# A change to a kernel

A Trainium2 kernel in raw Bass. Each change is traced through the code before it is run; then its result is given, and at the end why.

## The inputs

From the reference program:

~~~python
D_MODEL = 2048
BATCH = 1
SEQ = 256
DEPTH = 2
N_MIXERS = 2
PLE_DIM = 256
CONV_K = 31
FFN_CONV_K = 3
D_FF = 5632
DIFF_HEAD_DIM = 128
DIFF_HEADS = D_MODEL // (2 * DIFF_HEAD_DIM)
Q_BLOCK = 128
N_CONV_LAYERS = (DEPTH + 1) // 2
N_ATTN_LAYERS = DEPTH // 2
RMS_EPS = 1e-6
LN_EPS = 1e-5
MASK_VALUE = -1e30
kernel_name = "hybrid_conformer_conv_diff_attn_convffn"
_drawn_inputs = setup_inputs
def setup_inputs(seed: int = 0) -> dict:
    key = jax.random.key(seed)
    ks = jax.random.split(key, 32)
    D, F, dh = D_MODEL, D_FF, DIFF_HEAD_DIM
    na, nb = N_CONV_LAYERS, N_ATTN_LAYERS
    nrm = lambda k, shape, s: jax.random.normal(k, shape, jnp.float32) * s
    gain = lambda k, shape: 1.0 + 0.05 * jax.random.normal(k, shape, jnp.float32)
    return {
        "x": nrm(ks[0], (BATCH, SEQ, D), 1.0),
        "p": nrm(ks[1], (DEPTH, BATCH, SEQ, PLE_DIM), 1.0),
        "pre_mix_g": gain(ks[2], (DEPTH, D)),
        "post_mix_g": gain(ks[3], (DEPTH, D)),
        "conv_w_pw1": nrm(ks[4], (na, D, 2 * D), D ** -0.5),
        "conv_b_pw1": nrm(ks[5], (na, 2 * D), 0.02),
        "conv_w_dw": nrm(ks[6], (na, CONV_K, D), CONV_K ** -0.5),
        "conv_b_dw": nrm(ks[7], (na, D), 0.02),
        "conv_ln_g": gain(ks[8], (na, D)),
        "conv_ln_b": nrm(ks[9], (na, D), 0.02),
        "conv_w_pw2": nrm(ks[10], (na, D, D), D ** -0.5),
        "conv_b_pw2": nrm(ks[11], (na, D), 0.02),
        "attn_w_qkv": nrm(ks[12], (nb, D, 3 * D), D ** -0.5),
        "attn_lambda_q1": nrm(ks[13], (nb, dh), 0.1),
        "attn_lambda_k1": nrm(ks[14], (nb, dh), 0.1),
        "attn_lambda_q2": nrm(ks[15], (nb, dh), 0.1),
        "attn_lambda_k2": nrm(ks[16], (nb, dh), 0.1),
        "attn_subln_g": gain(ks[17], (nb, 2 * dh)),
        "attn_w_o": nrm(ks[18], (nb, D, D), D ** -0.5),
        "pre_ffn_g": gain(ks[19], (DEPTH, D)),
        "post_ffn_g": gain(ks[20], (DEPTH, D)),
        "ffn_w_in": nrm(ks[21], (DEPTH, D, 2 * F), D ** -0.5),
        "ffn_w_dw": nrm(ks[22], (DEPTH, FFN_CONV_K, 2 * F), FFN_CONV_K ** -0.5),
        "ffn_w_out": nrm(ks[23], (DEPTH, F, D), F ** -0.5),
        "ple_pre_g": gain(ks[24], (DEPTH, D)),
        "ple_w_gate": nrm(ks[25], (DEPTH, D, D), D ** -0.5),
        "ple_b_gate": nrm(ks[26], (DEPTH, D), 0.02),
        "ple_w_proj": nrm(ks[27], (DEPTH, PLE_DIM, D), PLE_DIM ** -0.5),
        "ple_post_g": gain(ks[28], (DEPTH, D)),
    }
def setup_inputs(seed=0):
    import zlib
    import numpy as np
    out = dict(_drawn_inputs(seed))
    spreads = {}
    factors = {'attn_lambda_q1': 64.0,
     'attn_lambda_k1': 54.752,
     'attn_subln_g': 2.691,
     'ple_pre_g': 4.48,
     'ple_b_gate': 24.143,
     'attn_lambda_q2': 6.281,
     'attn_lambda_k2': 6.853}
    for name, (base, spread) in spreads.items():
        noise = np.random.default_rng([zlib.crc32(name.encode()), seed]).standard_normal(out[name].shape)
        drawn = base * np.exp(spread * noise) if base else spread * noise
        out[name] = __import__('jax').numpy.asarray(drawn.astype(out[name].dtype))
    for name, factor in factors.items():
        out[name] = (out[name] * factor).astype(out[name].dtype)
    return out
~~~

## The kernel

This version passes the check below. Parts that the changes do not touch are left out, as marked.

~~~python
import math
from contextlib import ExitStack
import concourse.bass as bass
from concourse import mybir
F32 = mybir.dt.float32
F32R = mybir.dt.float32r
ALU = mybir.AluOpType
ACT = mybir.ActivationFunctionType
AX_X = mybir.AxisListType.X
P = 128
RING = 4
UNIT_KT = 2
# ... lines 13 to 17 left out
class Tally:
# ... lines 19 to 23 left out
    def value(self):
        return self.n if self.loop is None else self.loop[0] * self.loop[1] + self.n
# ... lines 26 to 31 left out
def plus(i, per, k):
    return k if i is None else i * per + k
def trunk(nc, t, out):
# ... lines 35 to 43 left out
    KT = D // P
# ... lines 45 to 47 left out
    UPC = KT // UNIT_KT
# ... lines 49 to 61 left out
    place, UNITS = {}, 0
    for name, units in (("pw2", NC * UPC),
# ... lines 64 to 66 left out
        place[name] = UNITS
# ... lines 68 to 70 left out
    for name in place:
        stage = name.rstrip("01")
        if name == "pw2" or stage in ("down", "gate", "proj", "gates", "v", "wo"):
# ... lines 74 to 76 left out
    ADD = {"mix0": 0, "ffn0": 1, "ple0": 2, "mix1": 3, "ffn1": 4, "ple1": 5}
    LEFT = {"ln": 0, "ffn0": 1, "ple0": 2, "mix1": 3, "attn": 4, "ffn1": 5, "ple1": 6}
    HNORM = {"mix0": 0, "ffn0": 1, "ple0": 2, "mix1": 3, "ffn1": 4, "ple1": 5}
# ... lines 80 to 185 left out
    with ctx:
        def sem(name):
            return ctx.enter_context(nc.semaphore(name))
        ps = ctx.enter_context(nc.psum_tensor("ps", [P, 8, UNIT_N], F32))
# ... lines 190 to 194 left out
        units_used = sem("units_used")
# ... lines 196 to 254 left out
        biased = sem("biased")
# ... lines 256 to 312 left out
        def _(sp):
# ... lines 314 to 317 left out
            def token_stage(name, w, units, chunks_per_loop=1):
                wv = w.rearrange("(k p) n -> p k n", p=P)
                with sp.Fori(0, w.shape[1] // (UNIT_N * chunks_per_loop)) as i:
                    for n in range(chunks_per_loop * units):
                        cc, j = divmod(n, units)
                        u = place[name] + n
                        columns = bass.ds(i * (chunks_per_loop * UNIT_N) + cc * UNIT_N, UNIT_N)
                        load(i, chunks_per_loop * units, u,
                             [(raw[:, u % RING, q], wv[:, UNIT_KT * j + q, columns]) for q in range(UNIT_KT)])
# ... lines 327 to 355 left out
            for units, c in (((), 0), ((0,), 1), ((1, 2), 2), ((3, 4), 3), (range(5, CH_GLU * UPC), None)):
                for u in units:
                    load_glu(u)
                if c is not None:
# ... lines 360 to 370 left out
            for layer in range(DEPTH):
                if layer == 1:
                    feature_stage("qk", t["attn_w_qkv"][0], 3, CH_QK)
                    token_stage("v", t["attn_w_qkv"][0, :, 2 * D:3 * D], UPC)
                    token_stage("wo", t["attn_w_o"][0], UPC)
                feature_stage(f"up{layer}", t["ffn_w_in"][layer], 2, CH_FFN)
                token_stage(f"down{layer}", t["ffn_w_out"][layer], FUPC, 2)
# ... lines 378 to 382 left out
                token_stage(f"gates{layer}", t["ple_w_gate"][layer][:, UNIT_N:], UPC)
# ... lines 384 to 449 left out
        def _(act):
            act.sem_inc(stats_done, 1)
            act.sem_inc(hstats_done, 1)
            def split(i, per, first, n):
                for u in range(first, first + n):
                    act.wait_ge(landed[u % RING], plus(i, 32 * per // RING, 32 * (u // RING + 1)))
                    act.wait_ge(units_used, plus(i, per, slot_free(u)))
                    nc.scalar.copy(w_hi[:, u % RING], raw[:, u % RING]).then_inc(hi_split, 1)
            def chunk(i, per, first, post, tail=0, done=0):
                n = UPC - max(tail, 1)
                split(i, per, first + RING + done, n - done)
# ... lines 461 to 464 left out
            def h_squares(norm, add=None, pieces=range(PIECES)):
                for n in pieces:
                    c, half, columns = piece(n)
                    if add is None:
# ... lines 469 to 489 left out
                split(None, 0, first + RING, 2)
                h_squares(left, add, range(PIECES // 2, PIECES))
                split(None, 0, first + RING + 2, 2)
            def keep_rstd(n, bank=6):
                act.wait_ge(spread, n)
                nc.scalar.copy(rstd_all[:], ps[:, bank, 0:T]).then_inc(rstd_all_ready, 1)
            def keep_columns(some):
                for g in some:
                    _, rows, of, first = groups[g]
                    act.wait_ge(cols_turned, g + 1 if g < 2 else len(groups))
                    dst = {"cols": cols, "conv": wconv}[of]
                    bank, at = column_bank(g)
                    nc.scalar.copy(dst[:, first:first + rows], ps[:, bank, at:at + rows]).then_inc(cols_ready, 1)
            keep_columns(range(1))
            h_squares("mix0", pieces=range(PIECES - HALVES))
            keep_columns(range(1, 2))
            h_squares("mix0", pieces=range(PIECES - HALVES, PIECES))
            keep_rstd(1, 4)
            keep_columns(range(2, len(groups)))
            act.wait_ge(cols_ready, len(groups))
            def gate_of(p):
                c, q = divmod(p, 2)
                if c:
                    wait_pair(act, p)
                    act.wait_ge(glu_done, p - 1)
                    source = ps[:, 4 * (c % 2) + 2 + q, 0:T]
                else:
                    act.wait_ge(glu_scaled, p + 1)
                    source = glu[:, 2 + q]
                nc.scalar.activation(glu_gate[:, q], source, ACT.Sigmoid, bias=col("conv_b_pw1", KT + p)).then_inc(gates_ready, 1)
            def square(p):
                if p < 2:
                    act.wait_ge(v_shifted, 1)
                else:
                    act.wait_ge(v_done, p + 1)
                nc.scalar.activation(vq[:, p, 1], vq[:, p, 0], ACT.Square).then_inc(squared, 1)
            def first_taps(p):
                act.wait_ge(glu_done, p + 1)
                if p >= 2:
                    act.wait_ge(v_done, p - 1)
                for n in range(2 * ACT_PAIRS):
                    k, a = divmod(n, 2)
                    if n == 1 and p >= 2:
                        continue
                    if p and k and a == 0:
                        act.wait_ge(products_added, (ACT_PAIRS - 1) * (p - 1) + (k - 1 or ACT_PAIRS - 1))
                    ins = nc.scalar.activation(acc2[:, p % 2, a] if k == 0 else products[:, k - 1, a], u_ext[:, p, n:n + T],
                                               ACT.Identity if n == 0 else ACT.Copy, scale=wconv[:, n * KT + p:n * KT + p + 1],
                                               bias=col("conv_b_dw", p) if n == 0 else 0.0)
                    if k and a == 1:
                        ins.then_inc(products_made, 1)
                        if p == PAIRS - 1 and k == 2:
                            square(p - 1)
                    if k == 0 and a == (p < 2):
                        ins.then_inc(accs_begun, 1)
            for p in range(PAIRS):
                gate_of(p)
                first_taps(p)
                if p == 2:
                    square(0)
                    square(1)
                    for n in range(PE_TAPS):
                        nc.scalar.activation(tap_diag[:, n], ident[:], ACT.Copy,
                                             scale=wconv[:, (CK - PE_TAPS + n) * KT + PAIRS - 1:(CK - PE_TAPS + n) * KT + PAIRS]).then_inc(diags_made, 1)
                if p == 1:
                    act.wait_ge(shift_made, 1)
                    nc.scalar.copy(nshift[:], ps[:, 0, 0:T]).then_inc(shift_ready, 1)
                if 3 <= p < PAIRS - 1:
                    square(p - 1)
                if p == PAIRS - 3:
                    act.wait_ge(glu_used, CH_GLU * UPC - 2 * UPC + 6)
                    split(None, 0, 0, 1)
            square(PAIRS - 1)
            nc.scalar.activation(h_sink[:, 0:1], glu_gate[:, 0, 0:1], ACT.Silu).then_inc(silu_loaded, 1)
            act.wait_ge(glu_used, CH_GLU * UPC)
            split(None, 0, 1, RING - 1)
            for g in range(KT // 2):
                act.wait_ge(scaled, g + 1)
                for kt in range(2 * g, 2 * g + 2):
                    nc.scalar.activation(vq[:, kt, 0], vq[:, kt, 0], ACT.Silu, bias=col("conv_ln_b", kt),
# ... lines 570 to 575 stand in the diff
                    def made(half):
                        if biases:
                            act.wait_ge(biased, c * HALVES + (half + 1))
                        else:
                            wait_chunk(act, name, c, half, plus(i, UPC, used(end)))
                    y_squares(c * HALVES + PIECES * ADD[add], lambda half: ps[:, c * HALVES + half], c, made)
                peeled = int(done > 0)
                if done:
# ... lines 584 to 590 stand in the diff
                    keep_rstd(4)
                    def qk_chunk(i, c, s, last):
                        per, first = 2 * UPC, place["qk"] + UPC * (c if i is None else s)
                        split(i, per, first + 2 * RING, RING)
                        act.wait_ge(units_used, plus(i, per, used(first + UPC)))
                        nc.scalar.copy(qk[:, c], ps[:, 4 * s:4 * s + 4, T:2 * T]).then_inc(low_copied, 1)
                        if not last:
                            split(i, per, first + UPC + RING, RING)
                    with act.Fori(0, CH_QK // 2 - 1) as i:
                        for s in range(2):
                            qk_chunk(i, i * 2 + s, s, False)
                    act.wait_ge(lam_sums, 2)
                    nc.scalar.activation(lam[:, 2:4], lam[:, 0:2], ACT.Exp).then_inc(lam_exps, 1)
                    qk_chunk(None, CH_QK - 2, 0, False)
                    qk_chunk(None, CH_QK - 1, 1, True)
                    def exponentials(b):
                        n = P * (b % 2 + 1)
                        act.wait_ge(max_ready, b + 1)
                        if b:
                            act.wait_ge(wts_ready, b)
                        for m in range(2):
                            ins = nc.scalar.activation(probs[:, m, 0:n], score[:, b % 2, m, 0:n], ACT.Exp,
                                                       bias=nmax[:, b % 2, m:m + 1], accum_out=esum[:, b % 2, m:m + 1])
                        ins.then_inc(exp_done, 1)
                    def copy_weights(b):
                        act.wait_ge(wts_turned, b + 1)
                        blocks = slice(0, 1) if b % 2 == 0 else slice(1, 3)
                        nc.scalar.copy(w_t[:, b // 2, blocks],
                                       ps[:, 6, 0:P * (b % 2 + 1)].rearrange("p (k q) -> p k q", q=P)).then_inc(w_t_ready, 1)
                    def copy_v(c):
                        act.wait_ge(units_used, used(place["v"] + UPC * (c + 1)))
                        for half in range(HALVES):
                            ins = nc.scalar.activation(v_sb[:, half, UNIT_N * c:UNIT_N * (c + 1)],
                                                       ps[:, 2 * (c % 2) + half], ACT.Copy, scale=rstd[:, half:half + 1])
                        ins.then_inc(v_ready, 1)
                    def o_squares(b):
                        act.wait_ge(o_copied, b + 1)
                        if b:
                            act.wait_ge(ostats_done, b)
                        nc.scalar.activation(h_sink[:, 0:2 * DH], hn[:, b % 2, 2 * DH * (b // 2):2 * DH * (b // 2 + 1)], ACT.Square,
                                             accum_out=ostat[:, b // 2, b % 2:b % 2 + 1]).then_inc(ostats_done, 1)
                    head_gain = lambda kt: lam[:, 6 + kt % 2:7 + kt % 2]
                    for a in range(STEPS):
                        if a in V_COPY:
                            copy_v(V_COPY[a])
                        split(None, 0, place["v"] + RING + V_POS[a] - V_NEW[a], V_NEW[a])
                        if a >= 2:
                            copy_weights(a - 2)
                        if a < BLOCKS:
                            exponentials(a)
                        if a > PV_LAG:
                            o_squares(a - PV_LAG - 1)
                    o_squares(BLOCKS - BPC - 1)
                    split(None, 0, place["v"] + RING + V_POS[-1], NC * UPC - V_POS[-1])
                    copy_v(NC - 1)
                    x_high("attn", head_gain, range(0, 4))
                    for b in range(BLOCKS - BPC, BLOCKS):
                        o_squares(b)
                    x_high("attn", head_gain, range(4, 12))
                    split(None, 0, place["wo"] + RING, 2)
                    x_high("attn", head_gain, range(12, KT))
                    token_stage("wo", "mix1", done=2)
                new_h(f"mix{layer}", f"ffn{layer}", lambda kt: col("pre_ffn_g", layer * KT + kt), place[f"up{layer}"])
                act.wait_ge(p_turned, layer + 1)
                nc.scalar.copy(p_x[:, :, 0], tiles[:, 14:16]).then_inc(p_hi, 1)
                keep_rstd((3, 5)[layer])
                def up_chunk(i, c, s):
                    per, first = 2 * UPC, place[f"up{layer}"] + UPC * s
                    def ahead(k):
                        split(i, per, first + UPC + RING + k, 1)
                    split(i, per, first + 2 * RING, RING)
                    act.wait_ge(units_used, plus(i, per, used(first + UPC)))
                    act.wait_ge(mid_ready, c + (layer * CH_FFN + 1))
                    nc.scalar.copy(ext[:, :, FK - 1:], ps[:, 4 * s:4 * s + 4, T:2 * T]).then_inc(low_copied, 1)
                    ahead(0)
                    act.wait_ge(set_free, c + (sets_before[f"up{layer}"] + 3))
                    for f in range(4):
                        ins = nc.scalar.activation(acc[:, f], ext[:, f, 0:T], ACT.Copy,
                                                   scale=col(f"ffn_tap{layer}0", c * 2 + (f if f < 2 else FT + f - 2)))
                    ins.then_inc(first_tap, 1)
# ... lines 671 to 680 left out
                def down_chunk(i, c, cc, last):
                    per, first = 2 * FUPC, place[f"down{layer}"] + FUPC * (c if i is None else cc)
# ... lines 683 to 704 left out
                def gate(i, c, tail=0):
# ... lines 706 to 708 left out
                    chunk(i, UPC, place[f"gates{layer}"] + (0 if i is not None else UPC * (c - 1)), post, tail)
# ... lines 710 to 722 left out
        def _(dve):
# ... lines 724 to 728 left out
            def split(i, per, first, n):
                for u in range(first, first + n):
                    dve.wait_ge(hi_split, plus(i, per, u + 1))
                    dve.wait_ge(units_used, plus(i, per, slot_free(u)))
                    nc.vector.tensor_tensor(w_lo[:, u % RING], raw[:, u % RING], w_hi[:, u % RING].bitcast(F32),
                                            ALU.subtract).then_inc(split_done, 1)
            def chunk(i, first, post, last=False, done=0):
                split(i, UPC, first + RING + done, UPC - 1 - done)
# ... lines 737 to 783 left out
            def add_bias(c, made, product, dst, scale=None):
                for half in range(HALVES):
                    made(half)
                    rows = bias[:, bass.ds(c * UNIT_N, UNIT_N)]
                    if scale is None:
# ... lines 789 to 801 left out
            dve.wait_ge(hstats_done, PIECES * (HNORM["mix0"] + 1) + 1)
# ... lines 803 to 833 left out
            def convolve(p, taps):
# ... lines 835 to 839 left out
                for n, tap in enumerate(taps):
                    a = n % 2
                    if made[a] is not None:
# ... lines 843 to 850 left out
                    if (n + 1) % each == 0 and 1 <= k < ACT_PAIRS - 1:
                        dve.wait_ge(products_made, (ACT_PAIRS - 1) * p + k + 1)
                        if k > 1:
                            dve.wait_ge(products_added, (ACT_PAIRS - 1) * p + k - 1)
                        nc.vector.tensor_tensor(sums, sums, products[:, k], ALU.add).then_inc(products_added, 1)
                dve.wait_ge(dve_step, step.value())
                dve.wait_ge(products_added, (ACT_PAIRS - 1) * p + ACT_PAIRS - 2)
            def join(p):
                both = acc2[:, p % 2]
                nc.vector.tensor_tensor(both, both, products[:, 0], ALU.add).then_inc(products_added, 1)
                dve.wait_ge(products_added, (ACT_PAIRS - 1) * (p + 1))
                if p == PAIRS - 1:
                    dve.wait_ge(pe_taps, 1)
                    step.mark(nc.vector.tensor_tensor(both[:, 0], ps[:, 6, 0:T], both[:, 0], ALU.add))
                    dve.wait_ge(dve_step, step.value())
                nc.vector.tensor_tensor(vq[:, p, 0], both[:, 0], both[:, 1], ALU.add).then_inc(v_done, 1)
            for p in range(PAIRS):
                if p == 1:
                    unscaled(1)
                gated(p)
                if p:
                    join(p - 1)
                if p == 2:
                    dve.wait_ge(shift_ready, 1)
                    dve.wait_ge(v_done, 2)
                    nc.vector.tensor_tensor(vq[:, 0:2, 0], vq[:, 0:2, 0], nshift[:].unsqueeze(1).to_broadcast([P, 2, T]),
                                            ALU.add).then_inc(v_shifted, 1)
                if 3 <= p < PAIRS - 1:
                    add_up(p - 2)
                taps = list(range(2 * ACT_PAIRS, CK - (PE_TAPS if p == PAIRS - 1 else 0)))
                convolve(p, taps if p < 2 else taps[0:1] + [1] + taps[1:])
                if p == PAIRS - 3:
                    split(None, 0, 0, 1)
            join(PAIRS - 1)
            mean = ps[:, 2, 0:T].unsqueeze(1).to_broadcast([P, 2, T])
            scale = ps[:, 7, 0:T].unsqueeze(1).to_broadcast([P, 2, T])
            def center(groups_of_two):
                for g in groups_of_two:
                    part = vq[:, 2 * g:2 * g + 2, 0]
                    nc.vector.tensor_tensor(part, part, mean, ALU.subtract).then_inc(centered, 1)
            def scale_up(g):
                dve.wait_ge(centered, g + 1)
                part = vq[:, 2 * g:2 * g + 2, 0]
                nc.vector.tensor_tensor(part, part, scale, ALU.mult).then_inc(scaled, 1)
            def low_of(g):
                tiles_of = slice(2 * g, 2 * g + 2)
                dve.wait_ge(x_hi, KT * LEFT["ln"] + 2 * (g + 1))
                nc.vector.tensor_tensor(x[:, tiles_of, 1], vq[:, tiles_of, 0], x[:, tiles_of, 0].bitcast(F32),
                                        ALU.subtract).then_inc(x_ready, 2)
            dve.wait_ge(mean_made, 1)
            center(range(1))
            dve.wait_ge(moments, 1)
            stats[0] += 1
            step.mark(nc.vector.tensor_copy(ssum[:], ps[:, 0:2, 0:1].rearrange("p a b -> p (a b)")))
            dve.wait_ge(dve_step, step.value())
            step.mark(nc.vector.tensor_tensor(ssum[:], ssum[:], ssum[:], ALU.mult))
            dve.wait_ge(dve_step, step.value())
            nc.vector.scalar_tensor_tensor(meansq[:], ps[:, 3:5, 0:1].rearrange("p a b -> p (a b)"), LN_EPS, ssum[:],
                                           ALU.add, ALU.subtract).then_inc(var_ready, 1)
            center(range(1, 3))
            dve.wait_ge(rstd_ready, stats[0])
            diagonals(lambda half: rstd[:, half:half + 1])
            center(range(3, 5))
            dve.wait_ge(spread, 2)
            scale_up(0)
            center(range(5, 6))
            scale_up(1)
            center(range(6, 7))
            low_of(0)
            split(None, 0, 1, 1)
            center(range(7, 8))
            scale_up(2)
            low_of(1)
            scale_up(3)
            split(None, 0, 2, 1)
            low_of(2)
            scale_up(4)
            scale_up(5)
            low_of(3)
            split(None, 0, 3, 1)
# ... lines 931 to 938 stand in the diff
                    dve.wait_ge(bias_landed, 16)
# ... lines 940 to 946 stand in the diff
                    chunk(None, place[name], lambda: post(None, 0), done=done)
                peeled = int(done > 0)
                with dve.Fori(0, NC - 1 - peeled) as i:
                    step.enter(i, HALVES)
# ... lines 951 to 957 stand in the diff
                    new_h(z_pieces, "mix1", lambda kt: col("pre_mix_g", KT + kt), place["qk"])
                    rstd_diagonals()
                    def qk_chunk(i, c, s, last):
                        per, first = 2 * UPC, place["qk"] + UPC * (c if i is None else s)
                        split(i, per, first + 2 * RING, RING)
                        dve.wait_ge(low_copied, c + (sets_before["qk"] + 1))
                        step.mark(nc.vector.tensor_tensor(qk[:, c], ps[:, 4 * s:4 * s + 4, 0:T], qk[:, c], ALU.add))
                        if not last:
                            split(i, per, first + UPC + RING, 1)
                        dve.wait_ge(dve_step, step.value())
                        nc.vector.tensor_tensor(qk[:, c], qk[:, c], rstd_tiles, ALU.mult).then_inc(set_free, 1)
                        if not last:
                            split(i, per, first + UPC + RING + 1, RING - 1)
                    dve.wait_ge(rstd_all_ready, 3)
                    with dve.Fori(0, CH_QK // 2 - 1) as i:
                        step.enter(i, 2)
                        for s in range(2):
                            qk_chunk(i, i * 2 + s, s, False)
                        step.leave(CH_QK // 2 - 1)
                    dve.wait_ge(lam_landed, 64)
                    for k in range(2):
                        nc.vector.tensor_tensor_reduce(lam_rows[:, 2 * k], lam_rows[:, 2 * k], lam_rows[:, 2 * k + 1], 1.0, 0.0,
                                                       ALU.mult, ALU.add, lam[:, k:k + 1]).then_inc(lam_sums, 1)
                    qk_chunk(None, CH_QK - 2, 0, False)
                    dve.wait_ge(lam_exps, 1)
                    step.mark(nc.vector.tensor_tensor(lam[:, 4:5], lam[:, 3:4], lam[:, 2:3], ALU.subtract))
                    dve.wait_ge(dve_step, step.value())
                    step.mark(nc.vector.tensor_scalar(lam[:, 5:6], lam[:, 4:5], -LAMBDA_INIT, None, ALU.add))
                    qk_chunk(None, CH_QK - 1, 1, True)
                    def maxima(a):
                        b, n = a % 2, P * (a % 2 + 1)
                        dve.wait_ge(scores_ready, a + 1)
                        shown = mask[:, T - n:T].unsqueeze(1).to_broadcast([P, 2, n])
                        step.mark(nc.vector.scalar_tensor_tensor(
                            score[:, b, :, 0:n], ps[:, 4 + a % 2].rearrange("p (m k) -> p m k", k=T)[:, :, 0:n], SCALE, shown,
                            ALU.mult, ALU.add))
                        dve.wait_ge(dve_step, step.value())
                        step.mark(nc.vector.tensor_reduce(nmax[:, b], score[:, b, :, 0:n], AX_X, ALU.max))
                        dve.wait_ge(dve_step, step.value())
                        nc.vector.tensor_scalar(nmax[:, b], nmax[:, b], -1.0, None, ALU.mult).then_inc(max_ready, 1)
                    def weights(a):
                        b, n = a % 2, P * (a % 2 + 1)
                        dve.wait_ge(exp_done, a + 1)
                        step.mark(nc.vector.reciprocal(coef[:, b], esum[:, b]))
                        dve.wait_ge(dve_step, step.value())
                        step.mark(nc.vector.tensor_scalar(coef[:, b, 1:2], coef[:, b, 1:2], lam[:, 5:6], None, ALU.mult))
                        if a >= 2:
                            dve.wait_ge(wts_turned, a - 1)
                        step.mark(nc.vector.tensor_scalar(wts[:, b, 0:n], probs[:, 0, 0:n], coef[:, b, 0:1], None, ALU.mult))
                        dve.wait_ge(dve_step, step.value())
                        nc.vector.scalar_tensor_tensor(wts[:, b, 0:n], probs[:, 1, 0:n], coef[:, b, 1:2], wts[:, b, 0:n],
                                                       ALU.mult, ALU.add).then_inc(wts_ready, 1)
                    dve.wait_ge(pool_consts, 8)
                    def copy_o(b):
                        dve.wait_ge(pv_done, b + 1)
                        bank = 7 if b < BLOCKS - BPC else 7 - b % BPC
                        nc.vector.tensor_copy(hn[:, b % 2, 2 * DH * (b // 2):2 * DH * (b // 2 + 1)], ps[:, bank, 0:2 * DH]).then_inc(o_copied, 1)
                    def head_means(c):
                        dve.wait_ge(ostats_done, BPC * (c + 1))
                        mine = slice(HALVES * c, HALVES * (c + 1))
                        stats[0] += 1
                        nc.vector.tensor_scalar(omean[:, mine], ostat[:, mine], 1.0 / (2 * DH), RMS_EPS, ALU.mult, ALU.add).then_inc(var_ready, 1)
                    def head_norm(c):
                        dve.wait_ge(rstd_ready, stats[0])
                        dve.wait_ge(o_copied, BPC * (c + 1))
                        for half in range(HALVES):
                            part = hn[:, half, UNIT_N * c:UNIT_N * (c + 1)].rearrange("p (a e) -> p a e", e=2 * DH)
                            nc.vector.tensor_tensor(part, part, orstd[:, 2 * c:2 * c + 2, half].unsqueeze(2).to_broadcast([P, 2, 2 * DH]),
                                                    ALU.mult).then_inc(hn_ready, 1)
                    head_gain = lambda kt: lam[:, 6 + kt % 2:7 + kt % 2]
                    for a in range(STEPS):
                        if a > PV_LAG:
                            copy_o(a - PV_LAG - 1)
                        if 1 <= a <= BLOCKS:
                            weights(a - 1)
                        split(None, 0, place["v"] + RING + V_POS[a] - V_NEW[a], V_NEW[a])
                        if a < BLOCKS:
                            maxima(a)
                        c, k = divmod(a - PV_LAG - 1, BPC)
                        if c >= 1 and k == 0:
# ... lines 1038 to 1053 left out
                    token_stage("wo", "mix1", done=2)
# ... lines 1055 to 1097 left out
                def down_chunk(i, c, cc, last):
                    per, first = 2 * FUPC, place[f"down{layer}"] + FUPC * (c if i is None else cc)
# ... lines 1100 to 1112 left out
                def gate_post(i, c):
                    def made(half):
                        if i is None and not c:
                            wait_chunk(dve, f"gate{layer}", 0, half, used(place[f"gate{layer}"] + UPC))
                        else:
                            end = place[f"gates{layer}"] + UPC * (c if i is None else 1)
                            wait_chunk(dve, f"gates{layer}", c - 1, half, plus(i, UPC, used(end)))
                    if i is not None or c:
# ... lines 1121 to 1123 left out
                    dve.wait_ge(proj_ready, NC * layer + (NC if i is not None or c else 1))
# ... lines 1125 to 1128 left out
                    times_gain(c * HALVES + PIECES * ADD[f"ple{layer}"], c,
                               lambda half: z[:, half, bass.ds(c * UNIT_N, UNIT_N)], i is None and c == NC - 1)
# ... lines 1131 to 1149 left out
        def _(pe):
# ... lines 1151 to 1175 left out
            def feature_chunk(i, per, name, s, c, left, n, between=None):
# ... lines 1177 to 1190 left out
                if i is None and n == 0:
# ... lines 1192 to 1195 left out
                for j in range(UPC):
                    if i is None and n == 0:
                        pe.wait_ge(x_ready, KT * LEFT[left] + max(2 * j + 2, KT // 2))
                    product(j, (2, 3) if j < early else (0, 1, 2, 3)).then_inc(units_used, 1)
                    if between is not None:
# ... lines 1201 to 1218 left out
            def token_chunk(i, first, bank, left=None, between=lambda j: None, start_with=4):
                for j in range(UPC):
                    u = first + j
                    if left is not None:
# ... lines 1223 to 1226 left out
            def token_stage(name, left, start_with=4):
                with pe.Fori(0, NC) as i:
                    token_chunk(i, place[name], lambda half: ps[:, i * HALVES + half], left, start_with=start_with)
# ... lines 1230 to 1333 left out
            token_stage("pw2", "ln", 2)
# ... lines 1335 to 1459 left out
~~~

## The check

Each version is built for the chip and then run in the instruction-level simulator with its race detector on. The run must end, and the outputs must be finite and agree with the reference within bounds. A version can fail by a data race, a semaphore race, a deadlock, NaN or inf, wrong values, a read of memory that it has not written, or a refusal by the build. The simulator fills memory that was never written with NaN and refuses most reads of bytes that still belong to an earlier tile.

## Change 1, to the kernel above

~~~diff
--- before.py
+++ after.py
@@ -570,6 +570,8 @@
                                          scale=col("conv_ln_g", kt)).then_inc(silu_ln, 1)
                 act.wait_ge(silu_ln, 2 * g + 2)
                 nc.scalar.copy(x[:, 2 * g:2 * g + 2, 0], vq[:, 2 * g:2 * g + 2, 0]).then_inc(x_hi, 2)
+                if g in (3, 5):
+                    split(None, 0, RING + g // 2 - 1, 1)
             def token_stage(name, add, biases=False, done=0):
                 def post(i, c):
                     end = place[name] + UPC * (c + 1 if i is None else 1 + peeled)
@@ -584,7 +586,7 @@
                     chunk(None, 0, place[name], lambda: post(None, 0), done=done)
                 with act.Fori(0, NC - peeled) as i:
                     chunk(i, UPC, place[name] + UPC * peeled, lambda: post(i, i + 1 if peeled else i))
-            token_stage("pw2", "mix0", biases=True)
+            token_stage("pw2", "mix0", biases=True, done=2)
             for layer in range(DEPTH):
                 if layer == 1:
                     new_h("ple0", "mix1", lambda kt: col("pre_mix_g", KT + kt), place["qk"])
@@ -931,8 +933,11 @@
             scale_up(6)
             low_of(4)
             scale_up(7)
-            for g in range(5, KT // 2):
-                low_of(g)
+            split(None, 0, RING, 1)
+            low_of(5)
+            low_of(6)
+            split(None, 0, RING + 1, 1)
+            low_of(7)
             def token_stage(name, add, biases=False, done=0):
                 dve.wait_ge(gain_landed, 16 * (ADD[add] + 1))
                 if biases:
@@ -940,7 +945,7 @@
                 def post(i, c):
                     bank = lambda half: ps[:, c * HALVES + half]
                     if biases:
-                        end = place[name] + UPC * (1 if i is not None else c + 1)
+                        end = place[name] + UPC * (1 + int(done > 0) if i is not None else c + 1)
                         add_bias(c, lambda half: wait_chunk(dve, name, c, half, plus(i, UPC, used(end))), bank, bank)
                     times_gain(c * HALVES + PIECES * ADD[add], c, bank, i is None and c == NC - 1)
                 if done:
@@ -951,7 +956,7 @@
                     chunk(i, place[name] + UPC * peeled, lambda: post(i, i + 1 if peeled else i))
                     step.leave(NC - 1 - peeled)
                 chunk(None, place[name] + UPC * (NC - 1), lambda: post(None, NC - 1), True)
-            token_stage("pw2", "mix0", biases=True)
+            token_stage("pw2", "mix0", biases=True, done=2)
             z_pieces = lambda c, half: z[:, half, UNIT_N * c:UNIT_N * (c + 1)]
             for layer in range(DEPTH):
                 if layer == 1:
~~~

### Trace

1. The diff, in order.
 - ACT LN loop: after `x_hi` at g=3 and g=5, one `split` of unit `RING + g//2 - 1` (raw, w_hi, `hi_split`).
 - ACT pw2 stage: `done=2`, so chunk 0 is peeled out of the Fori.
 - DVE tail of LN: `split` of unit 4 before `low_of(5)`, and of unit 5 between `low_of(6)` and `low_of(7)` (w_lo, `split_done`).
 - DVE `post`: `end` gains one chunk when peeled.
 - DVE pw2 stage: `done=2`.

2. Sizes. KT = 2048/128 = 16, UNIT_KT = 2, so UPC = 8. A token unit carries two kt. Weight unit ids for pw2 start at `place["pw2"]`, the first key inserted while UNITS is 0, so 0. NC = 4, since banks go as `c * HALVES + half` over 8 banks. RING is 4, so unit 4 takes slot 0 and unit 5 takes slot 1.

3. Which units does ACT split? Before the loop: `split(None, 0, 0, 1)` and `split(None, 0, 1, RING - 1)` give 0 to 3. In the loop: g=3 gives 4 + 1 - 1 = 4, and g=5 gives 4 + 2 - 1 = 5. The peeled chunk has n = 8 - 1 = 7, and `split(i, per, first + RING + done, n - done)` is 5 units from 6: 6 to 10. The remaining unit 11 stands in the left-out lines 461 to 464, which also run for the wo stage with `done=2`. The Fori has 3 trips with first = 8. Trip 0 starts at unit 12, trip 1 at 20, trip 2 at 28, and the last reaches 35. The former loop of 4 trips began at 4 and also ended at 35. There is no gap or repeat.

4. Which units does DVE split? 0 during the taps, then 1, 2, 3, then the new 4 and 5. The peeled chunk's `split(i, UPC, first + RING + done, UPC - 1 - done)` is 5 units from 6, to 10. The Fori covers `NC - 1 - peeled` = 2 trips with first = 8, for units 12.. and 20... The last chunk is `place + 24`, with units from 28. The order equals ACT's, so the wait `hi_split >= u + 1` names the right copy: unit 4 needs 5, and ACT has made five after g=3. With i None, `plus` returns k and the UPC argument is unused.

5. ACT wait values in the peeled form. `landed[0]` for unit 4 is 32 * 2 = 64. For unit 12 on trip 0 it is 32 * 4 = 128, and each trip adds 32 * 8 / 4 = 64, so unit 20 wants 192 = 32 * 6. These are right.

6. Can the early splits deadlock? ACT's split of 4 waits for `slot_free(4)`, whose body is left out; it must stand for the release of slot 0 by PE's unit 0. PE's unit 0 needs `split_done` for unit 0, given during the taps, and `x_ready` for the first tiles. `token_stage("pw2", "ln", 2)` passes a start of 2; the wait itself is left out. Read as tiles it is `low_of(0)`; read as units it is `low_of(1)`. DVE issues `low_of(0)` after `scale_up(1)` and `low_of(1)` after `scale_up(2)`. They want `x_hi` from ACT's g=0 and g=1, both before g=3. ACT at g=3 therefore waits for nothing that waits for it.

7. The DVE side of the same question. Before its split of 4, DVE has issued `scale_up(0..7)` and `low_of(0..4)`. ACT needs `scaled >= g + 1`, at most 8, so ACT can run every g without more from DVE. `low_of(4)` wants `x_hi` 10, ACT's g=4, which lies after ACT's split of unit 4. That split depends only on PE's unit 0 and the load, so it goes through. DVE's split of 4 then finds `hi_split` 5.

8. The split of 5 on ACT after g=5 needs `scaled` 6, already issued, and PE's unit 1. PE's unit 1 needs tiles 2 and 3 (`low_of(1)`) and `split_done` for unit 1, which DVE gives before `center(range(7, 8))`. Then `low_of(5)` wants `x_hi` 12, counted at g=5 before the split. `low_of(6)` wants 14 at g=6, after ACT's split of 5, which does not need `low_of(6)`. DVE's split of 5 wants `hi_split` 6, and `low_of(7)` wants 16. The chain closes without a cycle.

9. Does the load of unit 4 come in time? SP's `load` is left out, and so is its placement for pw2. Raw slot 0 is free once both splits of unit 0 are made, which precedes the LN loop. An SP wait on later LN work in those lines would stall it, but none is printed.

10. Could the new writes race? w_hi slot 0 and w_lo slot 0 are read by PE's unit 0, and each split waits `units_used` on its own engine before writing. DVE reads raw and w_hi after `hi_split`. The Trainium skill's vector page says that a same-engine read after write needs a semaphore; the new splits share no operand with `low_of` or `scale_up`, so none arises.

11. PSUM. DVE reads `mean` in bank 2 and `scale` in bank 7. Chunk 0 writes banks 0 and 1. Chunk 1 writes bank 2 from unit 8, after unit 7 needed `low_of(7)`, which follows every center and scale. Peeling changes only the readers' loops, not PE. The bank-collision rule of the Trainium skill's PSUM page stays met.

12. The DVE `post` values. Peeled `post(None, 0)`: end = 8, banks 0 and 1. Loop i=0: c = 1, end = 8 * 2 = 16, `plus(0, 8, used(16))`. i=1: c = 2, value used(16) + 8, meaning 24. Last: c = 3, end = 32. Without the edited line the loop would have waited for one chunk too few; with it the values match. ACT's `post` already has `1 + peeled`, and `made` waits `biased >= c*2 + half + 1` with c = i + 1, which follows DVE's `add_bias` order 0, 1, 2, 3.

13. Tally. `step.enter(i, HALVES)` and `step.leave(NC - 1 - peeled)` give 2 trips, with the peeled post's marks counted as plain ones beforehand. The bodies of `enter`, `add_bias` and `times_gain` are left out. The wo stage runs this peeled form with integer c = 0, and the last pw2 chunk runs `add_bias` with an integer c. No printed line depends on the peeled chunk having a register index.

14. Chunk 0 progress: ACT and DVE split up to unit 10, which needs PE's unit 6, before posting. PE's units 6 and 7 need tiles up to 16, all made before DVE enters the stage. DVE also waits `gain_landed` and `bias_landed` before the chunk, and both waits stay in place.

15. Forecast. Nothing certain or likely was found. The riskiest access is ACT's early write of w_hi slot 0 for unit 4 during the LN loop. It is closed by `act.wait_ge(units_used, plus(i, per, slot_free(u)))`, and that wait can be met because `low_of(0)` and `low_of(1)` come before it. A residual risk lies in the unprinted SP and PE waits.

Verdict before the run: it passes the check (chance of passing: 88 in 100).

### Result

The version passed the check. It also gave the right result on a Trainium2 chip.

## Why change 1 passed

A near version failed with a data race:

~~~text
PsumBankConflict: PSUM bank conflict (core 0): DVE READ(ps) and the earlier PE WRITE(ps) both use PSUM bank 3, partitions 0-31, and nothing orders them: the earlier instruction is PE instruction #798 and engine DVE is only synchronized with PE instructions through #792.
Prior Instruction I-9897 :  PE Matmult out=[dt.float32@ps_set:R[PE_tmp_9778][[4096, 128], [1, 512]]] in=[dt.float32r@w_hi_52_set+3584:[[4096, 128], [1, 512]], dt.float32r@x_50_set+8064:[[8192, 128], [1, 128]]] start_tensor_calc=False stop_tensor_calc=True tile_size=(128, 128) tile_position=(0, 0)  update:S[units_used]++1
[cut]
~~~

From that version to this one:

~~~diff
--- before.py
+++ after.py
@@ -946,5 +946,5 @@
                     bank = lambda half: ps[:, c * HALVES + half]
                     if biases:
-                        end = place[name] + UPC * (1 if i is not None else c + 1)
+                        end = place[name] + UPC * (1 + int(done > 0) if i is not None else c + 1)
                         add_bias(c, lambda half: wait_chunk(dve, name, c, half, plus(i, UPC, used(end))), bank, bank)
                     times_gain(c * HALVES + PIECES * ADD[add], c, bank, i is None and c == NC - 1)
~~~

The easiest place to break was the DVE drain of the first looped chunk. Peeling makes trip i handle chunk i + 1, so trip 0 reads banks 2 and 3 (`c * HALVES + half`, c = 1). Those banks are complete only after unit 15. The code keeps this right with `end = place[name] + UPC * (1 + int(done > 0) if i is not None else c + 1)`: trip 0 waits for used(16) and trip 1 for used(16) + 8, which stands for 24.

The near version kept `1`, so trip 0 waited for used(8), a count already passed. Its message fits. The read of bank 3 is c = 1, half 1. The PE write has `stop_tensor_calc=True`. Its `w_hi` offset 3584 is slot 3, second half, so likely unit 15, the last of chunk 1. DVE was ordered only through #792, six PE instructions before that write. Which wait gave that ordering cannot be read here, since the bodies of `wait_chunk` and `slot_free` are left out.

The rule comes from the message: a DVE read and a PE write in one PSUM bank must be ordered. The PSUM page of the Trainium skill says the same per bank and 32-partition quadrant, and that the chip raises an error rather than stalling. The near version on a chip: not run. The early splits are closed by the `units_used` waits in both `split` helpers, ACT's `landed` wait and DVE's `hi_split` wait.

The trace in hindsight. The forecast was right. Step 12 decided it: it recomputed `end` as 16, 24 and 32 and said the unedited line would wait for one chunk too few, which is what the near run shows. Steps 3, 6, 9, 11 and 13 rested partly on left-out lines: the tail of ACT's `chunk`, `slot_free`, SP's `load` placement, PE's tile waits, and the bodies of `enter` and `add_bias`. The pass settles for this build that the early splits of units 4 and 5 do not deadlock and that the `step` counts hold in the peeled form. The separate chip result shows right values there.

To carry over. When the first trip of a loop is peeled, recompute every wait threshold inside the loop that was written for trip i = chunk i, on each engine that drains the chunk, and compare it with the chunk the trip now reads.
